# A change to a kernel

A Trainium2 kernel in Tile. Each change is traced through the code before it is run; then its result is given, and at the end why.

## The inputs

From the reference program:

~~~python
D_MODEL = 1024
BATCH = 1
SEQ = 512
DEPTH = 2
HEAD_DIM = 64
N_TOK_HEADS = 12
N_KV_HEADS = 3
GQA_GROUP = N_TOK_HEADS // N_KV_HEADS
N_MEM_HEADS = 4
N_MEM = 256
Q_W = N_TOK_HEADS * HEAD_DIM
KV_W = N_KV_HEADS * HEAD_DIM
QM_W = N_MEM_HEADS * HEAD_DIM
IN_W = Q_W + 2 * KV_W + QM_W
MIX_WIDTH = Q_W + QM_W
D_FF = -(-8 * D_MODEL // (3 * 256)) * 256
N_MIXERS = 3
BLOCK = 128
A_RADIUS = 128
C_GROUPS = ((128, 1), (512, 4), (2048, 16))
ROPE_THETA = 500000.0
ROPE_DIMS = HEAD_DIM // 4
AXIAL_THETA = 10000.0
GRID_W = 64
EPS = 1e-6
N_A = (DEPTH + 2) // N_MIXERS
N_B = (DEPTH + 1) // N_MIXERS
ATTN_SCALE = HEAD_DIM ** -0.5
kernel_name = 'hybrid_interleaved_window_axial_dilated_encoder'
_drawn_inputs = setup_inputs
def setup_inputs(seed: int = 0) -> dict:
    key = jax.random.key(seed)
    ks = jax.random.split(key, 14)
    nrm = jax.random.normal
    f32 = jnp.float32
    return {
        'x': nrm(ks[0], (BATCH, SEQ, D_MODEL), f32),
        'mem': nrm(ks[1], (BATCH, N_MEM, D_MODEL), f32),
        'mem_norm_g': 1.0 + 0.02 * nrm(ks[2], (D_MODEL,), f32),
        'w_in': nrm(ks[3], (DEPTH, D_MODEL, IN_W), f32) * D_MODEL ** -0.5,
        'w_mem_kv': nrm(ks[4], (DEPTH, D_MODEL, 2 * QM_W), f32) * D_MODEL ** -0.5,
        'w_o': nrm(ks[5], (DEPTH, MIX_WIDTH, D_MODEL), f32) * MIX_WIDTH ** -0.5,
        'g_mix_pre': 1.0 + 0.02 * nrm(ks[6], (DEPTH, D_MODEL), f32),
        'g_mix_post': 1.0 + 0.02 * nrm(ks[7], (DEPTH, D_MODEL), f32),
        'attn_sink': 0.5 * nrm(ks[8], (N_A, N_TOK_HEADS), f32),
        'qk_norm_g': 1.0 + 0.02 * nrm(ks[9], (N_B, 2, HEAD_DIM), f32),
        'w_gate_up': nrm(ks[10], (DEPTH, D_MODEL, 2 * D_FF), f32) * D_MODEL ** -0.5,
        'w_down': nrm(ks[11], (DEPTH, D_FF, D_MODEL), f32) * D_FF ** -0.5,
        'g_ffn_pre': 1.0 + 0.02 * nrm(ks[12], (DEPTH, D_MODEL), f32),
        'g_ffn_post': 1.0 + 0.02 * nrm(ks[13], (DEPTH, D_MODEL), f32),
    }
def setup_inputs(seed=0):
    import zlib
    import numpy as np
    out = dict(_drawn_inputs(seed))
    spreads = {}
    factors = {'mem_norm_g': 4.064,
     'attn_sink': 64.0,
     'qk_norm_g': 8.0,
     'g_ffn_pre': 2.764,
     'g_ffn_post': 3.769}
    for name, (base, spread) in spreads.items():
        noise = np.random.default_rng([zlib.crc32(name.encode()), seed]).standard_normal(out[name].shape)
        drawn = base * np.exp(spread * noise) if base else spread * noise
        out[name] = __import__('jax').numpy.asarray(drawn.astype(out[name].dtype))
    for name, factor in factors.items():
        out[name] = (out[name] * factor).astype(out[name].dtype)
    return out
~~~

## The kernel

This version passes the check below. Parts that the changes do not touch are left out, as marked.

~~~python
import bisect
import itertools
from contextlib import ExitStack
import numpy as np
import concourse.bass as bass
from concourse import mybir
F32 = mybir.dt.float32
F32R = mybir.dt.float32r
AF = mybir.ActivationFunctionType
OP = mybir.AluOpType
AX = mybir.AxisListType
P = 128
S = 512
NT = S // P
D = 1024
KD = D // P
DEPTH = 2
NH = 12
NG = 3
NMH = 4
HD = 64
NMEM = 256
DFF = 2816
NF = DFF // P
EPS = 1e-6
NPART = 2
WPART = 2
BIG = 1e37
LOTS = ((0, 8), (8, 14), (14, 22))
PACE = [{'lag': 1.692, 'vlag': 0.479, 'jstep': 0.213, 'kstep': 0.375, 'klag': 0.742, 'qoff': [0.212, 0.126, 0.099], 'qlag': 1.02, 'late': 0.252, 'moff': -0.235, 'mdur': 0.562, 'mlag': 0.697, 'kw': [1, 0, 2, 0], 'mw': [2, 1, 1, 0], 'qw': [1, 0, 0, 1, 3, 3, 3, 3], 'hoff': 1.262, 'ow': 10.288, 'ox': 14.385, 'od': 0.906, 'hstep': 0.872, 'hlag': 1.742, 'hjstep': 0.135, 'hvlag': 0.751, 'owm': [3, 3, 3, 3, 3, 2, 0, 1], 'q0step': 0.27, 'q0off': -0.032, 'q0lag': 0.919, 'm0off': -0.078, 'm0dur': 0.002, 'm0lead': 1.887, 'mlead': 1.201, 'qlead': 0.921, 'q0lead': 1.555, 'qstep': 1.002, 'tw': [0, 0, 0, 1, 0, 1, 0, 0], 'h2off': 0}, {'lag': 1.824, 'vlag': 0.535, 'jstep': 0.218, 'kstep': 0.777, 'klag': 1.715, 'qoff': [-0.027, -0.162, -0.027], 'qlag': 1.189, 'late': 2.15, 'moff': -0.088, 'mdur': 0.384, 'mlag': 1.205, 'kw': [0, 0, 0, 0], 'mw': [2, 2, 0, 3], 'qw': [1, 0, 0, 0, 0, 3, 1, 1], 'hoff': 0, 'ow': 12.899, 'ox': 15.498, 'od': 0.513, 'hstep': 0.946, 'hlag': 1.847, 'hjstep': 0.295, 'hvlag': 0.568, 'owm': [3, 3, 3, 0, 3, 2, 0, 3], 'q0step': 0.718, 'q0off': -0.018, 'q0lag': 1.136, 'm0off': -1.059, 'm0dur': 0.171, 'm0lead': 2.465, 'mlead': 3.162, 'qlead': 1.895, 'q0lead': 1.42, 'qstep': 0.998, 'tw': [0, 1, 2, 3, 1, 0, 1, 0], 'h2off': 0.016}]
def _unit_layout(w, k0, nk, c0, nc_):
    v = w[k0 * P:(k0 + nk) * P, c0:c0 + nc_].reshape(nk, P, nc_)
    return v.transpose(1, 0, 2).reshape(P, nk * nc_)
AXIAL = np.concatenate([np.arange(0, 16), np.arange(32, 48), np.arange(16, 32), np.arange(48, 64)])
def _pack(w_in, w_mem_kv, w_o, w_gate_up, w_down):
    wkv = np.empty((DEPTH, 4, P, 768), np.float32)
    wq = np.empty((DEPTH, 4, 2, P, 1024), np.float32)
    wm = np.empty((DEPTH, 4, P, 1024), np.float32)
    wo = np.empty((DEPTH, 2, KD // 2, P, 1024), np.float32)
    wgu = np.empty((DEPTH, NF, 2, P, 1024), np.float32)
    wd = np.empty((DEPTH, 2, NF // 2, P, 1024), np.float32)
    qk = NH * HD + NG * HD
    cols = (np.arange(0, qk, HD)[:, None] + AXIAL[None, :]).reshape(-1)
    w_in = w_in.copy()
# ... lines 45 to 61 left out
    return dict(wkv=wkv, wq=wq, wm=wm, wo=wo, wgu=wgu, wd=wd)
# ... lines 63 to 69 left out
    def tab(pos, n, theta):
        e = (np.arange(0, n, 2, dtype=np.float32) / np.float32(n)).astype(np.float64)
        inv = (np.float64(theta) ** -e).astype(np.float32)
        ang = (pos.astype(np.float32)[:, None] * inv[None, :]).astype(np.float64)
        return np.cos(ang).astype(np.float32), np.sin(ang).astype(np.float32)
# ... lines 75 to 83 left out
def _rows(ap, n):
    return bass.AP(tensor=ap.tensor, offset=ap.offset, ap=[[0, P], [1, n]])
class Forms:
    def __init__(self, trunk, keep, tmp, hp):
        self.tr, self.nc = trunk, trunk.nc
        two = lambda pool, k, tag: [pool.tile([P, k, 256], F32R, tag=f"{tag}{z}", name=tag, bufs=1) for z in range(2)]
        self.a1, self.a22, self.a21 = two(keep, KD, "a1"), two(keep, 4, "a22"), two(tmp, 4, "a21")
        self.as1 = tmp.tile([P, KD, 256], F32, tag="as1", name="as1", bufs=1)
        self.tmp, self.hp, self.s, self.left = tmp, hp, None, []
    def new_s(self):
        sf = [[self.hp.tile([P, 4, S], F32R, tag=f"h{q}{z}", name="sf", bufs=1) for z in range(2)] for q in range(2)]
        self.s = {n: [sf[i // 2][z][:, :, i % 2 * 256:i % 2 * 256 + 256] for z in range(2)]
                  for i, n in enumerate(("nS1", "S2", "S3", "S4"))}
    def plain(self, z, k, q):
        return self.a1[z][:, k] if q == 0 else (self.a21, self.a22)[k // 4][z][:, k % 4]
    def form(self, name, z, k):
        if name in ("A11", "A12"):
            return self.a1[z][:, k + 4 * (name == "A12")]
        return self.a22[z][:, k] if name == "A22" else self.s[name][z][:, k]
    def turn(self, t, h):
# ... lines 104 to 107 left out
        for b in range(2):
            tp = tr.ps.tile([P, 4, P], F32, tag="t", name="tp", bufs=2)
# ... lines 110 to 125 left out
    def finish(self):
        tr, v = self.tr, self.nc.vector
        for c, a21, s1 in self.left:
            s2, s3, s4 = [self.temp(f"s{i}") for i in (2, 3, 4)]
            v.scalar_tensor_tensor(s2, s1, -1.0, self.as1[:, :4, c], op0=OP.mult, op1=OP.subtract)
            v.tensor_sub(s3, self.as1[:, :4, c], a21)
            v.scalar_tensor_tensor(s4, s2, -1.0, self.as1[:, 4:, c], op0=OP.mult, op1=OP.subtract)
            for n, x in (("S2", s2), ("nS1", s1), ("S3", s3), ("S4", s4)):
                tr.split(self.s[n][0][:, :, c], self.s[n][1][:, :, c], x)
    def temp(self, tag, n=1):
        return self.tmp.tile([P, 4, P], F32, tag="t" + tag, name=tag, bufs=n)
class Trunk:
    def __init__(self, tc, a):
        self.tc, self.nc, self.a = tc, tc.nc, a
    def pool(self, stack, name, side="left", **kw):
        return stack.enter_context(self.tc.tile_pool(name=name, bufs=1, side=side, reuse_waits="tile", **kw))
    def psum(self, stack, name):
        return stack.enter_context(self.tc.tile_pool(name=name, bufs=1, space=bass.MemoryType.PSUM,
                                                      reuse_waits="tile"))
    def unit(self, src, side=0, pool=None, parts=1, put=None, x=0, dst=None, key=None):
        nc, n = self.nc, src.shape[-1]
        def load():
            raw = self.wraw.tile([P, 1024], F32, tag="raw", name="raw", bufs=3)
            hi, lo = [(pool or self.whl).tile([P, 1024], F32R, tag=z, name=f"w{z}", bufs=4) for z in ("hi", "lo")]
            nc.sync.dma_start(raw[:, :n], src)
            return raw, hi, lo
        def part(t, c0, c1):
            raw, hi, lo = t
            self.split(hi[:, c0:c1], lo[:, c0:c1], raw[:, c0:c1], side)
        if put is None:
            t = load()
            for z in range(parts):
                part(t, z * n // parts, (z + 1) * n // parts)
            return t[1:]
        box = []
        def first():
            box.append(load())
            dst[key] = box[0][1:]
            part(box[0], 0, n // NPART)
        put(x, first)
        for z in range(1, NPART):
            put(x + z / 4, lambda z=z: part(box[0], z * n // NPART, (z + 1) * n // NPART))
    def side(self, l, key, u):
        return PACE[l][key][u]
    def mm3(self, out, lh, ll, rh, rl, first, last):
        mm = self.nc.tensor.matmul
        mm(out, lh, rh, start=first, stop=False)
        mm(out, lh, rl, start=False, stop=False)
        mm(out, ll, rh, start=False, stop=last)
    def split(self, hi, lo, src, pool=0):
        nc = self.nc
        if pool & 2:
            nc.gpsimd.tensor_scalar(hi, src, 1.0, 1.0, op0=OP.mult, op1=OP.mult)
        else:
            nc.scalar.activation(hi, src, AF.Copy)
        if pool & 1:
            nc.gpsimd.tensor_tensor(lo, src, hi.bitcast(F32), op=OP.subtract)
        else:
            nc.vector.tensor_sub(lo, src, hi.bitcast(F32))
    def split_scaled(self, hi, lo, src, r):
        self.nc.scalar.activation(hi, src, AF.Copy, scale=r)
        self.nc.vector.scalar_tensor_tensor(lo, src, r, hi.bitcast(F32), op0=OP.mult, op1=OP.subtract)
    def rstd(self, r, ss, n):
        g = self.nc.gpsimd
        g.tensor_scalar(r, ss, 1.0 / n, EPS, op0=OP.mult, op1=OP.add)
        g.tensor_tensor(r, r, self.mhalf[:, :r.shape[1]], op=OP.pow)
    def mean_square(self, x, ss, scratch):
        self.nc.scalar.activation(scratch, x, AF.Square, scale=D ** -0.5, accum_out=ss)
    def first_half(self, ss):
        e = self.small.tile([P, 1], F32, tag="e", name="e", bufs=8)
        self.nc.gpsimd.tensor_scalar(e, ss, 1.0, EPS, op0=OP.mult, op1=OP.add)
        return e
    def rstd2(self, r, e, ss):
        g = self.nc.gpsimd
        g.tensor_tensor(r, e, ss, op=OP.add)
        g.tensor_tensor(r, r, self.mhalf[:, :1], op=OP.pow)
    def norm_pool(self, stack):
        self.npool = self.pool(stack, "norm", side="right")
    def gain(self, src, tag):
        g = self.npool.tile([P, D], F32, tag=tag, name="gain", bufs=1)
        self.nc.sync.dma_start(g, _rows(src, D))
        return g
    def pre_norm(self, xt, g, his, los, t, scratch, nq=4, rs=None, h=None, parts=1):
        nc = self.nc
        if h is None:
            h = self.hbuf.tile([P, D], F32, tag="h", name="h", bufs=2)
        ss = self.small.tile([P, 2], F32, tag="ss", name="ss", bufs=4)
        r = rs[:, t:t + 1] if rs is not None else self.small.tile([P, 1], F32, tag="r", name="r", bufs=4)
# ... lines 214 to 225 left out
        def turn():
            for b in range(2):
                tp = self.ps.tile([P, 4, P], F32, tag="t", name="tp", bufs=2)
                for k in range(4):
                    nc.tensor.transpose(tp[:, k], h[:, (4 * b + k) * P:(4 * b + k + 1) * P], self.ident)
                k0 = 4 * b
                sl = (slice(None), slice(k0 % nq, k0 % nq + 4), slice(t * P, (t + 1) * P))
                self.split(his[k0 // nq][sl], los[k0 // nq][sl], tp)
        return turn
    def scale_rows(self, rs):
        self.rs = rs
        self.rq = self.small.tile([P, NT], F32, tag="rq", name="rq", bufs=2)
        self.nc.gpsimd.tensor_scalar(self.rq, rs, -(HD ** -0.5), 1.0, op0=OP.mult, op1=OP.mult)
    def new_rs(self):
        return self.small.tile([P, NT], F32, tag="rs", name="rs", bufs=3)
    def bank(self):
        tag, bufs = (("acc", 2), ("acc", 2), ("s", 3), ("s", 3), ("s", 3), ("pv", 1))[self.nbank % 6]
        self.nbank += 1
        return self.ps.tile([P, 512], F32, tag=tag, name="ps", bufs=bufs)
    def new_hT(self):
        self.hT = [[self.hp.tile([P, 4, S], F32R, tag=f"h{q}{z}", name="hT", bufs=1) for q in range(2)]
                   for z in range(2)]
        return self.hT
    def ready(self, key):
        if key in self.late:
            self.late.pop(key)()
    def hslice(self, z, k, c0, c1):
        return self.hT[z][k // 4][:, k % 4, c0:c1]
    def mem_pieces(self, l, mk, put, x0, dx, lag, xw):
        w, ps = {}, []
        for u in range(4):
            self.unit(self.a["wm"][l, u], self.side(l, "mw", u), put=put, x=xw[u], dst=w, key=u)
        def prod(u, m):
            if u == 0:
                ps.append(self.ps.tile([P, 512], F32, tag="s", name="ps", bufs=3))
            for k in (2 * u, 2 * u + 1):
                ms = (slice(None), k, slice(m * P, (m + 1) * P))
                c = slice((k % 2) * 512, (k % 2) * 512 + 512)
                self.mm3(ps[m], self.mT[:, 0][ms], self.mT[:, 1][ms], w[u][0][:, c], w[u][1][:, c],
                         k == 0, k == KD - 1)
            if u < 3:
                return
            kv = ps[m].rearrange("p (z h d) -> p z h d", z=2, d=HD)
            k2 = self.core.tile([P, 4, 3 * HD], F32R, tag="q2", name="k2", bufs=3)
            r = self.rm[:, m:m + 1]
            self.split_scaled(k2[:, :, :HD], k2[:, :, HD:P], kv[:, 0], r)
            self.again(k2)
            self.split_scaled(mk["v"][:, m, :, :HD], mk["v"][:, m, :, HD:], kv[:, 1], r)
            put(x0[3] + dx[3] + m * dx[3] / 2 + lag, lambda: self.keys(k2, mk["a"], mk["b"], m, 4))
        for u in range(4):
            for m in range(2):
                put(x0[u] + m * dx[u] / 2, lambda u=u, m=m: prod(u, m))
    def again(self, k2):
        self.nc.gpsimd.tensor_scalar(k2[:, :, P:], k2[:, :, :HD].bitcast(F32), 1.0, 1.0, op0=OP.mult, op1=OP.mult)
    def keys(self, k2, ka, kb, t, n):
        nc = self.nc
        tp = self.ps.tile([P, 4, P], F32, tag="t", name="tp", bufs=2)
        for h in range(n):
            nc.tensor.transpose(tp[:, h].bitcast(F32R), k2[:, h, :P], self.identr)
        c = slice(t * P, (t + 1) * P)
        nc.scalar.activation(ka[:, :, c], tp[:, :n], AF.Copy)
        tp = self.ps.tile([P, 4, P], F32, tag="t", name="tp", bufs=2)
        for h in range(n):
            nc.tensor.transpose(tp[:, h].bitcast(F32R), k2[:, h, HD:], self.identr)
        nc.vector.tensor_copy(kb[:, :, c], tp[:, :n])
    def rope_a(self, x, t, n):
        v = self.nc.vector
        tmp = self.core.tile([P, 4, 16], F32, tag="rt", name="rt", bufs=2)
        cs, sn = self.ropet[:, 0, t], self.ropet[:, 1, t]
        v.tensor_mul(tmp[:, :n, 0:8], x[:, :n, 8:16], sn[:, None, 0:8].to_broadcast([P, n, 8]))
        v.tensor_mul(tmp[:, :n, 8:16], x[:, :n, 0:8], sn[:, None, 8:16].to_broadcast([P, n, 8]))
        v.tensor_mul(x[:, :n, 0:16], x[:, :n, 0:16], cs[:, None, :].to_broadcast([P, n, 16]))
        v.tensor_add(x[:, :n, 0:16], x[:, :n, 0:16], tmp[:, :n])
    def rope_b(self, x, t, n, z):
        nc = self.nc
        v = nc.vector
        sq = self.core.tile([P, 4, HD], F32, tag="rt", name="sq", bufs=2)
        ss = self.small.tile([P, 4], F32, tag="ss4", name="ss4", bufs=2)
        nc.scalar.activation(sq[:, :n], x[:, :n], AF.Square)
        v.tensor_reduce(ss[:, :n], sq[:, :n], axis=AX.X, op=OP.add)
        r = self.small.tile([P, 4], F32, tag=f"r4{z}", name="r4", bufs=2 if z else 12)
# ... lines 307 to 309 left out
        tmp = self.core.tile([P, 4, HD], F32, tag="rt", name="rt", bufs=2)
# ... lines 311 to 317 left out
    def rope(self, l, x, t, n, z):
        return self.rope_a(x, t, n) if l == 0 else self.rope_b(x, t, n, z)
    def kv_pieces(self, l):
        nc = self.nc
        self.ka = self.core.tile([P, NG, S], F32R, name="ka", tag="ka")
        self.kb = self.core.tile([P, NG, S], F32R, name="kb", tag="kb")
        self.vs = self.core.tile([P, NT, NG, P], F32R, name="vs", tag="vs")
        w = self.wkv if l == 0 else [self.unit(self.a["wkv"][l, u], side=self.side(l, "kw", u)) for u in range(4)]
        def prod(t, st, u):
            self.ready(t)
            if u == 0:
                st["ps"] = self.ps.tile([P, 512], F32, tag="acc", name="ps", bufs=2)
            ps = st["ps"]
            for k in (2 * u, 2 * u + 1):
                c = slice((k % 2) * 384, (k % 2) * 384 + 384)
                self.mm3(ps[:, :384], self.hslice(0, k, t * P, t * P + P), self.hslice(1, k, t * P, t * P + P),
                         w[u][0][:, c], w[u][1][:, c], k == 0, k == KD - 1)
            if u == 3:
                kv = ps[:, :384].rearrange("p (z h d) -> p z h d", z=2, d=HD)
                r = self.rs[:, t:t + 1]
                self.split_scaled(self.vs[:, t, :, :HD], self.vs[:, t, :, HD:], kv[:, 1], r)
                kx = self.core.tile([P, 4, HD], F32, tag="qx", name="kx", bufs=3)
                ins = nc.scalar.activation(kx[:, :NG], kv[:, 0], AF.Copy, scale=r).ins
                if l:
                    with self.tc.issue_after(ins):
                        z, ks = t // 2, slice(t % 2 * 4, t % 2 * 4 + 4)
                        nc.sync.dma_start(self.mT[:, z, ks].bitcast(F32), self.spill[:, z, ks])
                self.rope(l, kx, t, NG, 1)
                st["k2"] = self.core.tile([P, 4, 3 * HD], F32R, tag="q2", name="k2", bufs=3)
                self.split(st["k2"][:, :NG, :HD], st["k2"][:, :NG, HD:P], kx[:, :NG])
                self.again(st["k2"][:, :NG])
# ... lines 349 to 354 left out
    def q_pieces(self, l, c, qTs, put, x0, lead):
# ... lines 356 to 360 left out
        def prod(t, st, u):
            self.ready(t)
            if c not in qTs:
                qTs[c] = self.core.tile([P, 4, S], F32R, tag="qT", name="qT", bufs=2)
            if u == 0:
                st["ps"] = self.ps.tile([P, 512], F32, tag="acc", name="ps", bufs=2)
            ps = st["ps"]
            for k in (2 * u, 2 * u + 1):
                cs = slice((k % 4) * 256, (k % 4) * 256 + 256)
                self.mm3(ps[:, :256], self.hslice(0, k, t * P, t * P + P), self.hslice(1, k, t * P, t * P + P),
                         w[k // 4][0][:, cs], w[k // 4][1][:, cs], k == 0, k == KD - 1)
            if u == 3:
                qx = self.core.tile([P, 4, HD], F32, tag="qx", name="qx", bufs=3)
                q = ps[:, :256].rearrange("p (h d) -> p h d", d=HD)
                if l == 1 and c < 3:
                    nc.scalar.activation(qx, q, AF.Copy, scale=self.rs[:, t:t + 1])
                else:
                    nc.scalar.activation(qx, q, AF.Copy, scale=self.rq[:, t:t + 1])
                if c < 3:
                    self.rq4[c, t] = self.rope(l, qx, t, 4, 0)
                st["q2"] = self.core.tile([P, 4, 3 * HD], F32R, tag="q2", name="q2", bufs=3)
                self.split(st["q2"][:, :, :HD], st["q2"][:, :, HD:P], qx)
        def stage(t, st):
            if c:
                tp = self.ps.tile([P, 4, P], F32, tag="acc", name="tp", bufs=2)
            else:
                tp = self.ps.tile([P, 4, P], F32, tag="t", name="tp", bufs=2)
            for h in range(4):
                nc.tensor.transpose(tp[:, h].bitcast(F32R), st["q2"][:, h, :P], self.identr)
            nc.scalar.activation(qTs[c][:, :, t * P:(t + 1) * P], tp, AF.Copy)
        out = []
        for t in range(NT):
            st = {}
            out.append(([lambda t=t, st=st, u=u: prod(t, st, u) for u in range(4)],
                        lambda t=t, st=st: stage(t, st)))
        return out
    def score(self, hd, i):
        nc = self.nc
        nk, sink = hd["nk"], hd["sink"]
        if i == 0:
            hd["rng"] = [(max(0, z - 1), min(NT, z + 2)) if sink is not None else (0, nk) for z in range(NT)]
            hd["nm"] = self.small.tile([P, 4], F32, tag="nm", name="nm", bufs=4)
            hd["den"] = self.small.tile([P, 4], F32, tag="den", name="den", bufs=4)
# ... lines 404 to 407 left out
        s = self.ps.tile([P, 512], F32, tag="s", name="s", bufs=3)
# ... lines 409 to 411 left out
        p = self.core.tile([P, self.pbufs[0]], F32, tag="p", name="p", bufs=self.pbufs[1])
        src = s
        if sink is not None:
            off = (k0 - i + 1) * P
            nc.vector.tensor_tensor_reduce(p[:, :n], s[:, :n], self.mask[:, off:off + n], scale=1.0,
# ... lines 417 to 419 left out
        else:
            nc.vector.tensor_reduce(nm[:, i:i + 1], s[:, :n], axis=AX.X, op=OP.max if hd["norm"] else OP.min)
        bias, scale = nm[:, i:i + 1], -1.0
        if hd["norm"]:
            r = self.rq4[hd["hg"] // 4, i][:, hd["hg"] % 4:hd["hg"] % 4 + 1]
            bias, scale = self.small.tile([P, 1], F32, tag="nb", name="nb", bufs=6), r
            nc.vector.tensor_scalar(bias, nm[:, i:i + 1], r, -1.0, op0=OP.mult, op1=OP.mult)
        nc.scalar.activation(p[:, :n], src[:, :n], AF.Exp, bias=bias, scale=scale, accum_out=den[:, i:i + 1])
        hd["p"].append(p)
        if i == NT - 1:
            self.normalise(hd)
    def score_mem(self, hd, i):
        nc = self.nc
        if i == 0:
            hd["rng"] = [(0, 2)] * NT
            hd["nm"] = self.small.tile([P, 4], F32, tag="nm", name="nm", bufs=4)
            hd["den"] = self.small.tile([P, 4], F32, tag="den", name="den", bufs=4)
            hd["p"] = []
        nm, den = hd["nm"], hd["den"]
        s = self.ps.tile([P, 2, NMEM], F32, tag="s", name="s", bufs=3)
# ... lines 440 to 444 left out
        for z in range(2):
            p = self.core.tile([P, self.pbufs[0]], F32, tag="p", name="p", bufs=self.pbufs[1])
            nc.scalar.activation(p[:, :NMEM], s[:, z], AF.Exp, bias=nm[:, i + z:i + z + 1], scale=-1.0,
                                 accum_out=den[:, i + z:i + z + 1])
            hd["p"].append(p)
        if i == 2:
            self.normalise(hd)
    def normalise(self, hd):
        nc, sink, nm, den = self.nc, hd["sink"], hd["nm"], hd["den"]
        rd = self.small.tile([P, 4], F32, tag="rd", name="rd", bufs=4)
        if sink is not None:
            es = self.small.tile([P, 4], F32, tag="es", name="es", bufs=3)
            nc.scalar.activation(es, nm, AF.Exp, bias=self.sink[:, sink:sink + 1], scale=1.0)
            nc.vector.tensor_add(den, den, es)
        nc.vector.reciprocal(rd, den)
        for z, (k0, k1) in enumerate(hd["rng"]):
            n = (k1 - k0) * P
            self.pooled = nc.gpsimd.tensor_scalar(hd["p"][z][:, :n], hd["p"][z][:, :n], rd[:, z:z + 1], 1.0,
                                                  op0=OP.mult, op1=OP.mult)
    def turn(self, hd, j):
# ... lines 465 to 467 left out
        tp = self.ps.tile([P, 4, P], F32, tag="t", name="tp", bufs=2)
# ... lines 469 to 471 left out
        th = self.core.tile([P, 4, P], F32R, tag="th", name="th", bufs=4)
        tl = self.core.tile([P, 4, P], F32R, tag="tl", name="tl", bufs=4)
# ... lines 474 to 476 left out
    def value(self, hd, j):
        nc = self.nc
        if j == 0:
            hd["o"] = self.ps.tile([P, S], F32, tag="pv", name="o", bufs=1)
# ... lines 481 to 490 left out
        tmp = self.core.tile([P, S], F32, tag="tmp", name="tmp", bufs=2)
        nc.scalar.activation(tmp[here], o[there], AF.Copy)
        nc.vector.tensor_add(self.tok[here, hg // 2], o[here], tmp[here])
    def consts(self, glob, tmp):
        nc, a = self.nc, self.a
        self.ropet = glob.tile([P, 2, NT, 16], F32, name="ropet")
        nc.gpsimd.dma_start(self.ropet.rearrange("p a t d -> p (a t d)"), a["ropea"])
        self.sink = glob.tile([P, NH], F32, name="sink")
        self.nsink = glob.tile([P, NH], F32, name="nsink")
        nc.gpsimd.dma_start(self.sink, _rows(a["attn_sink"], NH))
        nc.gpsimd.tensor_scalar(self.nsink, self.sink, -1.0, 1.0, op0=OP.mult, op1=OP.mult)
        rt = tmp.tile([P, 2, NT, HD], F32, name="ropeb")
        nc.gpsimd.dma_start(rt.rearrange("p a t d -> p (a t d)"), a["ropeb"])
        g = tmp.tile([P, 2, HD], F32, name="qkg")
        nc.gpsimd.dma_start(g.rearrange("p z d -> p (z d)"), _rows(a["qk_norm_g"], 2 * HD))
        nc.gpsimd.tensor_scalar(g[:, 0], g[:, 0], HD ** -0.5, 1.0, op0=OP.mult, op1=OP.mult)
        self.gt = glob.tile([P, 2, 2, NT, HD], F32, name="gt")
# ... lines 508 to 513 left out
    def mixer(self, l, mkp, late, tokp):
        nc = self.nc
        pc = PACE[l]
        if l == 0:
            self.mask = self.core.tile([P, 3 * P], F32, name="mask", tag="mask")
# ... lines 519 to 521 left out
        self.rq4 = {}
        def put(x, f):
            bisect.insort(items, (x, next(count), f), key=lambda z: (-z[0], -z[1]))
        def lay(tiles, x0, dx, lag, due):
            for t, (prods, last) in enumerate(tiles):
                for u, f in enumerate(prods):
                    put(x0 + (t + u / len(prods)) * dx, f)
                put(min(x0 + (t + 1) * dx + lag, due(t) - 0.001), last)
        def keys():
            for m in range(2):
                self.ready(("m", m))
            mk.update({z: mkp.tile([P, NMH, NMEM], F32R, name=f"km{z}", tag=f"km{z}", bufs=1) for z in "ab"})
            mk["v"] = mkp.tile([P, 2, NMH, P], F32R, name="vm", tag="vm", bufs=1)
        def tok():
            if l == 0:
                nc.sync.dma_start(self.spill, self.mT.bitcast(F32))
            self.tok = tokp.tile([P, KD, S], F32, tag="tok", name="tok", bufs=1)
        def heads():
            for hg in range(NH + NMH):
                c, h = divmod(hg, 4)
                hd = dict(hg=hg, norm=l == 1 and c < 3, q=lambda c=c, h=h: qT[c][:, h], sink=hg if l == 0 and c < 3 else None)
                if c < 3:
                    hd.update(nk=NT, ka=lambda c=c: self.ka[:, c], kb=lambda c=c: self.kb[:, c],
                              v=lambda j, c=c: self.vs[:, j, c])
                else:
                    hd.update(nk=2, ka=lambda h=h: mk["a"][:, h], kb=lambda h=h: mk["b"][:, h],
                              v=lambda j, h=h: mk["v"][:, j, h])
                x0 = hg if c < 3 else NH + (hg - NH) * pc["hstep"]
                for i in range(0, NT, 1 if c < 3 else 2):
                    if c < 3:
                        put(x0 + i / 4, lambda hd=hd, i=i: self.score(hd, i))
                    else:
                        put(x0 + (i / 4 + pc["h2off"]) * pc["hstep"], lambda hd=hd, i=i: self.score_mem(hd, i))
                for j in range(hd["nk"]):
                    x = x0 + (pc["lag"] + j * pc["jstep"] if c < 3 else pc["hlag"] + j * pc["hjstep"])
                    put(x, lambda hd=hd, j=j: self.turn(hd, j))
                    put(x + pc["vlag" if c < 3 else "hvlag"], lambda hd=hd, j=j: self.value(hd, j))
# ... lines 559 to 561 left out
        self.late = late
        for z, key in enumerate(list(late)):
# ... lines 564 to 571 left out
        xw = [xm[0] - pc["m0lead"], xm[1] - pc["m0lead"] + 0.01, xm[2] - pc["mlead"], xm[3] - pc["mlead"] + 0.01]
# ... lines 573 to 577 left out
        xs = [max(2 * z + 1 + pc["lag"] + pc["vlag"] + 3 * pc["jstep"], 7 + 4 * pc["qstep"] + pc["qoff"][2] + pc["hoff"]) + 0.01
              for z in range(6)]
# ... lines 580 to 585 left out
    def post_norm(self, t, og, y, e, ss, gn, resid, dst, rs, h=None):
        nc = self.nc
        xt = self.npool.tile([P, D], F32, tag="x", name="xt", bufs=2)
        nc.sync.dma_start(xt, resid[t])
        r = self.small.tile([P, 1], F32, tag="ro", name="ro", bufs=4)
        self.rstd2(r, e, ss)
        for z in range(2):
            c = slice(512 * z, 512 * z + 512)
            nc.vector.scalar_tensor_tensor(y[:, c], og[z], r, xt[:, c], op0=OP.mult, op1=OP.add)
            if gn is None and t == NT - 1:
                nc.sync.dma_start(dst[t][:, c], y[:, c])
        if gn is not None or t < NT - 1:
            nc.sync.dma_start(dst[t], y)
        if gn is not None:
            return self.pre_norm(y, gn, self.hT and self.hT[0], self.hT and self.hT[1], t, xt, rs=rs, h=h)
    def junk(self):
        return self.npool.tile([P, 512], F32, tag="junk", name="junk", bufs=1)
    def prod(self, ps, get, nk, k, t, wu):
        c = slice((k % 2) * 512, (k % 2) * 512 + 512)
        self.mm3(ps, get(0, k, t), get(1, k, t), wu[0][:, c], wu[1][:, c], k == 0, k == nk - 1)
    def heads_out(self, l, put, xw, xs, x0, dx):
        self.nbank = 0
        self.wo, self.po, self.th = {}, [], {}
        for u in range(4):
            self.unit(self.a["wo"][l, 0, u], self.side(l, "owm", u), put=put, x=xw + u / 4, dst=self.wo, key=u)
        def part(k):
            if k % 4 == 0:
                self.th[k // 4] = [self.hp.tile([P, 4, S], F32R, tag=f"h{k // 4}{z}", name="th", bufs=1)
                                   for z in range(2)]
            self.split(self.th[k // 4][0][:, k % 4], self.th[k // 4][1][:, k % 4], self.tok[:, k],
                       self.side(l, "tw", k))
        def prod(k):
            if k == 0:
                self.po.extend(self.bank() for _ in range(2))
            for t in range(2):
                self.prod(self.po[t], self.heads, KD, k, t, self.wo[k // 2])
        for k in range(KD):
            put(xs[k], lambda k=k: part(k))
        for k in range(NH // 2):
            put(max(x0 + k * dx, xs[k] + 0.001), lambda k=k: prod(k))
    def heads(self, z, k, t):
        return self.th[k // 4][z][:, k % 4, t * P:(t + 1) * P]
    def mix_out(self, l, forms, resid, dst):
        a, nc = self.a, self.nc
        g, gn = self.gain(a["g_mix_post"][l], "gpost"), self.gain(a["g_ffn_pre"][l], "gpre")
        po = self.po + [self.bank() for _ in range(2)]
        w1 = []
        for u in range(4):
            for k in (2 * u, 2 * u + 1):
                for t in range(0 if k >= NH // 2 else 2, NT):
                    self.prod(po[t], self.heads, KD, k, t, self.wo[u])
            w1.append(self.unit(a["wo"][l, 1, u], parts=WPART, side=self.side(l, "owm", 4 + u)))
        ss, e, y = [], [], []
        for t in range(NT):
            ss.append(self.small.tile([P, 2], F32, tag="ss2", name="ss2", bufs=4))
            y.append(self.npool.tile([P, D], F32, tag=f"y{t}", name="y", bufs=1))
            self.mean_square(po[t], ss[t][:, 0:1], self.junk())
            e.append(self.first_half(ss[t][:, 0:1]))
            nc.vector.tensor_mul(y[t][:, :512], po[t], g[:, :512])
        late = {}
        for t in range(NT):
            ps = self.bank()
            for k in range(KD):
                if t == NT - 1 and k == KD // 2:
                    late.pop(1)()
                self.prod(ps, self.heads, KD, k, t, w1[k // 2])
            if t == 2:
                late.pop(0)()
            self.mean_square(ps, ss[t][:, 1:2], self.junk())
            nc.vector.tensor_mul(y[t][:, 512:], ps, g[:, 512:])
            h = self.npool.tile([P, D], F32, tag="h", name="h", bufs=2)
            self.post_norm(t, [y[t][:, 512 * z:512 * z + 512] for z in range(2)], y[t], e[t], ss[t][:, 1:2], gn, resid,
                           dst, None, h)
            late[t] = lambda t=t, h=h: forms.turn(t, h)
        return late
    def down(self, get, w, fs, c, o, head=None):
        nc = self.nc
        for h in range(2):
            ps = head["ps"] if h == 0 else [self.tagged(z) for z in ("s", "pv", "acc", "acc")]
            for u in range(len(fs) // 2):
                wu = head["w"] if (h, u) == (0, 0) else self.unit(w[h, fs[0] // 2 + u])
                for t in range(0 if h or u else 2, NT):
                    self.down_prod(ps[t], get, fs, u, t, wu)
# ... lines 669 to 674 left out
    def down_prod(self, ps, get, fs, u, t, wu):
        for z in range(2):
            k = 2 * u + z
            c = slice(z * 512, z * 512 + 512)
            self.mm3(ps, get(0, k, t), get(1, k, t), wu[0][:, c], wu[1][:, c], k == 0, k == len(fs) - 1)
    def tagged(self, tag):
        return self.ps.tile([P, 512], F32, tag=tag, name="ps", bufs={"acc": 2, "s": 3, "pv": 1, "t": 2}[tag])
    def ffn_out(self, get, w, fs, o, head, gpost, gpre, resid, dst, rs):
        nc = self.nc
        g = self.gain(gpost, "gpost")
        gn = self.gain(gpre, "gpre") if gpre is not None else None
        ss = self.small.tile([P, NT, 2], F32, tag="sso", name="sso", bufs=2)
        nu = len(fs) // 2
        def join(ps, t, h):
            c = slice(512 * h, 512 * h + 512)
            nc.vector.tensor_add(o[t][:, c], o[t][:, c], ps)
            self.mean_square(o[t][:, c], ss[:, t, h:h + 1], self.junk())
            if h == 0:
                e.append(self.first_half(ss[:, t, 0:1]))
            nc.vector.tensor_mul(o[t][:, c], o[t][:, c], g[:, c])
        e, ps = [], head["ps"]
        for u in range(nu):
            wu = head["w"] if u == 0 else self.unit(w[0, fs[0] // 2 + u])
            for t in range(0 if u else 2, NT):
                self.down_prod(ps[t], get, fs, u, t, wu)
        for t in range(NT):
            join(ps[t], t, 0)
        wu = [self.unit(w[1, fs[0] // 2 + u]) for u in range(nu)]
        if gn is not None:
            self.new_hT()
        late = {}
        for t in range(NT):
            ps = self.tagged(("s", "pv", "acc", "acc")[t])
            for u in range(nu):
                self.down_prod(ps, get, fs, u, t, wu[u])
            if gn is not None and t >= 2:
                late.pop(t - 2)()
            join(ps, t, 1)
            late[t] = self.post_norm(t, [o[t][:, 512 * z:512 * z + 512] for z in range(2)], o[t], e[t], ss[:, t, 1:2],
                                     gn, resid, dst, rs)
        if rs is not None:
            self.scale_rows(rs)
        return late
    def ffn(self, l, pools, forms, late, done):
        nc = self.nc
        f32r = lambda pool, shape, tag, n=1: pool.tile(shape, F32R, tag=tag, name=tag, bufs=n)
        F, o, gu, tmp = {}, [], pools["gu"], None
        w, raw, st = {}, {}, {}
        def units(f):
            w[f] = [self.unit(self.a["wgu"][l, f, b]) for b in range(2)]
        def plain(f, b, q, pg):
            c = slice(256 * q, 256 * q + 256)
            for k in range(KD):
                s = slice(k * P, (k + 1) * P)
                self.mm3(pg[b][:, c], w[f][b][0][:, s], w[f][b][1][:, s], forms.plain(0, k, q), forms.plain(1, k, q),
                         k == 0, k == KD - 1)
        def hidden(i):
            return [f32r(pools["f"], [P, S], f"f{z}{i}") for z in range(2)]
        def temp(tag, n=512):
            return tmp.tile([P, n], F32, tag=tag, name=tag, bufs=2 if n == 512 else 1)
        def act(f, pg):
            s = temp("s")
            nc.scalar.activation(s, pg[0], AF.Silu)
            nc.vector.tensor_mul(s, s, pg[1])
            F[f] = hidden(f)
            self.split(F[f][0], F[f][1], s)
        def pair(f, key, src, n=1024):
            hi, lo = [self.whl.tile([P, 1024], F32R, tag=z, name=f"w{z}", bufs=4) for z in ("hi", "lo")]
            self.split(hi[:, :n], lo[:, :n], src)
            st[f][key] = (hi, lo)
        def prep_a(f):
            st[f] = {}
            src = self.a["wgu"][l, f]
            ra = self.wraw.tile([P, 1024], F32, tag="raw", name="raw", bufs=3)
            nc.sync.dma_start(ra, src[0])
            raw[f] = ra
            pair(f, "a", ra)
        def load_b(f):
            src = self.a["wgu"][l, f]
            ru, rb = [gu.tile([P, 1024], F32, tag=z, name=z, bufs=2) for z in ("ru", "rb")]
            nc.sync.dma_start(rb, src[1])
            nc.vector.tensor_add(ru[:, :512], raw[f][:, :512], rb[:, :512])
            nc.vector.tensor_add(rb[:, :512], rb[:, :512], rb[:, 512:])
            st[f].update(ru=ru, rb=rb)
        def prep_c(f):
            ru, rb = st[f]["ru"], st[f]["rb"]
            nc.vector.tensor_add(ru[:, 512:], ru[:, :512], rb[:, 512:])
            pair(f, "c", ru)
        def prep_b(f):
            pair(f, "b", st[f]["rb"])
        def prep_d(f):
            nc.vector.tensor_add(raw[f][:, 512:], raw[f][:, 512:], st[f]["ru"][:, 512:])
            pair(f, "d", raw[f][:, 512:], 512)
        def seven(f, out, key, z, form, start):
            wh, wl = st[f][key]
            for k in range(4):
                s = slice((4 * z + k) * P, (4 * z + k + 1) * P)
                mm = nc.tensor.matmul
                rh, rl = forms.form(form, 0, k), forms.form(form, 1, k)
                mm(out, wh[:, s], rh, start=start and k == 0, stop=False, skip_group_check=True)
                mm(out, wl[:, s], rh, start=False, stop=False, skip_group_check=True)
                mm(out, wh[:, s], rl, start=False, stop=k == 3, skip_group_check=True)
        def copy(f, tag, src):
            st[f][tag] = temp(tag, 256)
            nc.scalar.activation(st[f][tag], src, AF.Copy)
        def p1(f):
            st[f]["x"] = self.tagged("s")[:, :256]
            seven(f, st[f]["x"], "a", 0, "A11", True)
            copy(f, "p1", st[f]["x"])
        def p2(f):
            z = self.tagged("acc")[:, :256]
            seven(f, z, "a", 1, "A12", True)
            s = st[f]["s"] = temp("s")
            nc.vector.tensor_add(s[:, :256], z, st[f]["p1"])
            nc.scalar.activation(s[:, :256], s[:, :256], AF.Silu)
# ... lines 790 to 841 left out
        o = [op.tile([P, D], F32, tag=f"o{t}", name="o", bufs=1) for t in range(NT)]
# ... lines 843 to 862 left out
            def first():
                head["w"] = self.unit(self.a["wd"][l][0, f0 // 2])
                head["ps"] = [self.tagged("acc"), self.tagged("acc")]
                self.down_prod(head["ps"][0], get, fs, 0, 0, head["w"])
            def second():
                self.down_prod(head["ps"][1], get, fs, 0, 1, head["w"])
                head["ps"] += [self.tagged("s"), self.tagged("s")]
# ... lines 870 to 876 left out
    def start(self, mkp):
        nc, a = self.nc, self.a
        late = {}
        with ExitStack() as st:
# ... lines 881 to 883 left out
            def rows(src, tag):
                xt = self.npool.tile([P, D], F32, tag=tag, name="xt", bufs=2)
                nc.sync.dma_start(xt, src)
                return xt
            def norm(xt, g, dst, t, r, h=None, parts=1):
                scr = tmp.tile([P, D], F32, tag="scr", name="scr", bufs=1)
                return self.pre_norm(xt, g, dst[0], dst[1], t, scr, nq=4 if h is None else KD, rs=r, h=h,
                                     parts=parts)
            xt = self.npool.tile([P, D], F32, tag="x", name="xt", bufs=2)
            g0 = self.npool.tile([P, D], F32, tag="gpre", name="gain", bufs=1)
# ... lines 894 to 904 left out
            for m in range(2):
                xt = rows(a["mem"][0, m * P:(m + 1) * P], "xy"[m])
                h = mkp.tile([P, D], F32, tag=("kma", "kmb")[m], name="mh", bufs=1)
                late["m", m] = norm(xt, gm, [[self.mT[:, 0]], [self.mT[:, 1]]], m, self.rm, h=h)
            self.consts(self.glob, tmp)
        return late
    def run(self):
        tc, nc, a = self.tc, self.nc, self.a
        with ExitStack() as top:
            top.enter_context(tc.manual_schedule(engines={mybir.EngineType.PE}))
            glob = self.glob = self.pool(top, "glob")
            self.small = self.pool(top, "small")
            self.wraw = self.pool(top, "wraw")
            self.whl = self.pool(top, "whl")
            self.ps, self.nbank = self.psum(top, "ps"), 0
            dram = top.enter_context(tc.tile_pool(name="dram", bufs=1, space=bass.MemoryType.DRAM))
            xs = [[dram.tile([P, D], F32, name=f"x{i}{t}", tag=f"x{i}{t}") for t in range(NT)] for i in range(3)]
            self.spill = dram.tile([P, 2, KD, NMEM], F32, name="smem", tag="smem")
            x0 = [a["x"][0, t * P:(t + 1) * P] for t in range(NT)]
            out = [a["out"][0, t * P:(t + 1) * P] for t in range(NT)]
            self.ident = glob.tile([P, P], F32, name="ident")
            nc.sync.dma_start(self.ident, a["ident"])
            self.identr = glob.tile([P, P], F32R, name="identr")
            nc.scalar.activation(self.identr, self.ident, AF.Copy)
            self.mhalf = glob.tile([P, 4], F32, name="mhalf")
# ... lines 930 to 936 left out
            for l in range(DEPTH):
# ... lines 938 to 942 left out
                self.mT = tokp.tile([P, 2, KD, NMEM], F32R, tag="tok", name="mT", bufs=1)
# ... lines 944 to 975 left out
def kernel(x, mem, mem_norm_g, w_in, w_mem_kv, w_o, g_mix_pre, g_mix_post, attn_sink,
# ... lines 977 to 989 left out
    for name, v in ins.items():
        arrays[f"in_{name}_dram"] = v
        aps[name] = nc.dram_tensor(f"in_{name}_dram", v.shape, mybir.dt.from_np(v.dtype), kind="ExternalInput").ap()
    aps["out"] = nc.dram_tensor("out_0_dram", (1, S, D), F32, kind="ExternalOutput").ap()
# ... lines 994 to 998 left out
~~~

## The check

Each version is built for the chip and then run in the instruction-level simulator with its race detector on. The run must end, and the outputs must be finite and agree with the reference within bounds. A version can fail by a data race, a semaphore race, a deadlock, NaN or inf, wrong values, a read of memory that it has not written, or a refusal by the build. The simulator fills memory that was never written with NaN and refuses most reads of bytes that still belong to an earlier tile. Tile gives a tile its slot at its first write; tiles of one tag take their slots in the order in which the code first writes them, while other ready work may be reordered; a deadlock over slots is found when the kernel is built.

## Change 1, to the kernel above

~~~diff
--- before.py
+++ after.py
@@ -26,8 +26,9 @@
 NPART = 2
 WPART = 2
 BIG = 1e37
+NFILL = 3
 LOTS = ((0, 8), (8, 14), (14, 22))
-PACE = [{'lag': 1.692, 'vlag': 0.479, 'jstep': 0.213, 'kstep': 0.375, 'klag': 0.742, 'qoff': [0.212, 0.126, 0.099], 'qlag': 1.02, 'late': 0.252, 'moff': -0.235, 'mdur': 0.562, 'mlag': 0.697, 'kw': [1, 0, 2, 0], 'mw': [2, 1, 1, 0], 'qw': [1, 0, 0, 1, 3, 3, 3, 3], 'hoff': 1.262, 'ow': 10.288, 'ox': 14.385, 'od': 0.906, 'hstep': 0.872, 'hlag': 1.742, 'hjstep': 0.135, 'hvlag': 0.751, 'owm': [3, 3, 3, 3, 3, 2, 0, 1], 'q0step': 0.27, 'q0off': -0.032, 'q0lag': 0.919, 'm0off': -0.078, 'm0dur': 0.002, 'm0lead': 1.887, 'mlead': 1.201, 'qlead': 0.921, 'q0lead': 1.555, 'qstep': 1.002, 'tw': [0, 0, 0, 1, 0, 1, 0, 0], 'h2off': 0}, {'lag': 1.824, 'vlag': 0.535, 'jstep': 0.218, 'kstep': 0.777, 'klag': 1.715, 'qoff': [-0.027, -0.162, -0.027], 'qlag': 1.189, 'late': 2.15, 'moff': -0.088, 'mdur': 0.384, 'mlag': 1.205, 'kw': [0, 0, 0, 0], 'mw': [2, 2, 0, 3], 'qw': [1, 0, 0, 0, 0, 3, 1, 1], 'hoff': 0, 'ow': 12.899, 'ox': 15.498, 'od': 0.513, 'hstep': 0.946, 'hlag': 1.847, 'hjstep': 0.295, 'hvlag': 0.568, 'owm': [3, 3, 3, 0, 3, 2, 0, 3], 'q0step': 0.718, 'q0off': -0.018, 'q0lag': 1.136, 'm0off': -1.059, 'm0dur': 0.171, 'm0lead': 2.465, 'mlead': 3.162, 'qlead': 1.895, 'q0lead': 1.42, 'qstep': 0.998, 'tw': [0, 1, 2, 3, 1, 0, 1, 0], 'h2off': 0.016}]
+PACE = [{'lag': 1.692, 'vlag': 0.479, 'jstep': 0.213, 'kstep': 0.375, 'klag': 0.742, 'qoff': [0.212, 0.126, 0.099], 'qlag': 1.02, 'late': 0.252, 'moff': -0.235, 'mdur': 0.562, 'mlag': 0.697, 'kw': [1, 0, 2, 0], 'mw': [2, 1, 1, 0], 'qw': [1, 0, 0, 1, 3, 3, 3, 3], 'hoff': 0, 'ow': [10.3, 10.8, 12.2, 13.2], 'ox': 11.4, 'od': 0.3, 'hstep': 0.872, 'hlag': 1.742, 'hjstep': 0.135, 'hvlag': 0.751, 'owm': [0, 0, 0, 0, 0, 0, 0, 0], 'q0step': 0.27, 'q0off': -0.032, 'q0lag': 0.919, 'm0off': -0.078, 'm0dur': 0.002, 'm0lead': 1.887, 'mlead': 1.201, 'qlead': 0.921, 'q0lead': 1.555, 'qstep': 1.002, 'tw': [0, 0, 0, 0, 0, 0, 0, 0], 'h2off': 0}, {'lag': 1.824, 'vlag': 0.535, 'jstep': 0.218, 'kstep': 0.777, 'klag': 1.715, 'qoff': [-0.027, -0.162, -0.027], 'qlag': 1.189, 'late': 2.15, 'moff': -0.088, 'mdur': 0.384, 'mlag': 1.205, 'kw': [0, 0, 0, 0], 'mw': [0, 0, 0, 0], 'qw': [0, 0, 0, 0, 0, 3, 1, 1], 'hoff': 0, 'ow': [10.2, 10.7, 12.2, 13.2], 'ox': 11.3, 'od': 0.3, 'hstep': 0.946, 'hlag': 1.847, 'hjstep': 0.295, 'hvlag': 0.568, 'owm': [0, 0, 0, 0, 0, 0, 0, 0], 'q0step': 0.718, 'q0off': -0.018, 'q0lag': 1.136, 'm0off': -1.059, 'm0dur': 0.171, 'm0lead': 2.465, 'mlead': 3.162, 'qlead': 1.895, 'q0lead': 1.42, 'qstep': 0.998, 'tw': [0, 0, 0, 0, 0, 0, 0, 0], 'h2off': 0.016}]
 def _unit_layout(w, k0, nk, c0, nc_):
     v = w[k0 * P:(k0 + nk) * P, c0:c0 + nc_].reshape(nk, P, nc_)
     return v.transpose(1, 0, 2).reshape(P, nk * nc_)
@@ -239,9 +240,8 @@
     def new_rs(self):
         return self.small.tile([P, NT], F32, tag="rs", name="rs", bufs=3)
     def bank(self):
-        tag, bufs = (("acc", 2), ("acc", 2), ("s", 3), ("s", 3), ("s", 3), ("pv", 1))[self.nbank % 6]
         self.nbank += 1
-        return self.ps.tile([P, 512], F32, tag=tag, name="ps", bufs=bufs)
+        return self.tagged(("acc", "acc", "s", "s", "s", "pv")[(self.nbank - 1) % 6])
     def new_hT(self):
         self.hT = [[self.hp.tile([P, 4, S], F32R, tag=f"h{q}{z}", name="hT", bufs=1) for q in range(2)]
                    for z in range(2)]
@@ -257,7 +257,7 @@
             self.unit(self.a["wm"][l, u], self.side(l, "mw", u), put=put, x=xw[u], dst=w, key=u)
         def prod(u, m):
             if u == 0:
-                ps.append(self.ps.tile([P, 512], F32, tag="s", name="ps", bufs=3))
+                ps.append(self.tagged("s"))
             for k in (2 * u, 2 * u + 1):
                 ms = (slice(None), k, slice(m * P, (m + 1) * P))
                 c = slice((k % 2) * 512, (k % 2) * 512 + 512)
@@ -322,7 +322,7 @@
         self.ka = self.core.tile([P, NG, S], F32R, name="ka", tag="ka")
         self.kb = self.core.tile([P, NG, S], F32R, name="kb", tag="kb")
         self.vs = self.core.tile([P, NT, NG, P], F32R, name="vs", tag="vs")
-        w = self.wkv if l == 0 else [self.unit(self.a["wkv"][l, u], side=self.side(l, "kw", u)) for u in range(4)]
+        w = self.wkv
         def prod(t, st, u):
             self.ready(t)
             if u == 0:
@@ -381,7 +381,7 @@
                 st["q2"] = self.core.tile([P, 4, 3 * HD], F32R, tag="q2", name="q2", bufs=3)
                 self.split(st["q2"][:, :, :HD], st["q2"][:, :, HD:P], qx)
         def stage(t, st):
-            if c:
+            if c and (c, t) not in ((3, 2), (3, 3)):
                 tp = self.ps.tile([P, 4, P], F32, tag="acc", name="tp", bufs=2)
             else:
                 tp = self.ps.tile([P, 4, P], F32, tag="t", name="tp", bufs=2)
@@ -405,7 +405,7 @@
         nm, den = hd["nm"], hd["den"]
         k0, k1 = hd["rng"][i]
         n = (k1 - k0) * P
-        s = self.ps.tile([P, 512], F32, tag="s", name="s", bufs=3)
+        s = self.tagged("s", "s")
         qi = hd["q"]()[:, i * P:(i + 1) * P]
         nc.tensor.matmul(s[:, :n], qi, hd["ka"]()[:, k0 * P:k1 * P], start=True, stop=False)
         nc.tensor.matmul(s[:, :n], qi, hd["kb"]()[:, k0 * P:k1 * P], start=False, stop=True)
@@ -436,7 +436,7 @@
             hd["den"] = self.small.tile([P, 4], F32, tag="den", name="den", bufs=4)
             hd["p"] = []
         nm, den = hd["nm"], hd["den"]
-        s = self.ps.tile([P, 2, NMEM], F32, tag="s", name="s", bufs=3)
+        s = self.tagged("s", "s").rearrange("p (z n) -> p z n", z=2)
         for z in range(2):
             qi = hd["q"]()[:, (i + z) * P:(i + z + 1) * P]
             nc.tensor.matmul(s[:, z], qi, hd["ka"](), start=True, stop=False)
@@ -607,32 +607,35 @@
         self.nbank = 0
         self.wo, self.po, self.th = {}, [], {}
         for u in range(4):
-            self.unit(self.a["wo"][l, 0, u], self.side(l, "owm", u), put=put, x=xw + u / 4, dst=self.wo, key=u)
+            self.unit(self.a["wo"][l, 0, u], self.side(l, "owm", u), put=put, x=xw[u], dst=self.wo, key=u)
         def part(k):
             if k % 4 == 0:
                 self.th[k // 4] = [self.hp.tile([P, 4, S], F32R, tag=f"h{k // 4}{z}", name="th", bufs=1)
                                    for z in range(2)]
             self.split(self.th[k // 4][0][:, k % 4], self.th[k // 4][1][:, k % 4], self.tok[:, k],
                        self.side(l, "tw", k))
-        def prod(k):
-            if k == 0:
-                self.po.extend(self.bank() for _ in range(2))
-            for t in range(2):
-                self.prod(self.po[t], self.heads, KD, k, t, self.wo[k // 2])
+        def prod(k, t):
+            if t == len(self.po):
+                self.po.append(self.bank())
+                if t == 2:
+                    self.held = self.turns.pop()
+            self.prod(self.po[t], self.heads, KD, k, t, self.wo[k // 2])
         for k in range(KD):
-            put(xs[k], lambda k=k: part(k))
+            put(max(xs[k], x0 + (NFILL * k - 1.5) * dx) if k < NH // 2 else xs[k], lambda k=k: part(k))
         for k in range(NH // 2):
-            put(max(x0 + k * dx, xs[k] + 0.001), lambda k=k: prod(k))
+            for t in range(NFILL):
+                put(max(x0 + (NFILL * k + t) * dx, xs[k] + 0.001 * (t + 1)), lambda k=k, t=t: prod(k, t))
     def heads(self, z, k, t):
         return self.th[k // 4][z][:, k % 4, t * P:(t + 1) * P]
     def mix_out(self, l, forms, resid, dst):
         a, nc = self.a, self.nc
         g, gn = self.gain(a["g_mix_post"][l], "gpost"), self.gain(a["g_ffn_pre"][l], "gpre")
-        po = self.po + [self.bank() for _ in range(2)]
+        po = self.po + [self.bank() for _ in range(NT - NFILL)]
+        self.turns.insert(0, self.held)
         w1 = []
         for u in range(4):
             for k in (2 * u, 2 * u + 1):
-                for t in range(0 if k >= NH // 2 else 2, NT):
+                for t in range(0 if k >= NH // 2 else NFILL, NT):
                     self.prod(po[t], self.heads, KD, k, t, self.wo[u])
             w1.append(self.unit(a["wo"][l, 1, u], parts=WPART, side=self.side(l, "owm", 4 + u)))
         ss, e, y = [], [], []
@@ -677,8 +680,11 @@
             k = 2 * u + z
             c = slice(z * 512, z * 512 + 512)
             self.mm3(ps, get(0, k, t), get(1, k, t), wu[0][:, c], wu[1][:, c], k == 0, k == len(fs) - 1)
-    def tagged(self, tag):
-        return self.ps.tile([P, 512], F32, tag=tag, name="ps", bufs={"acc": 2, "s": 3, "pv": 1, "t": 2}[tag])
+    def tagged(self, tag, name="ps"):
+        if tag == "s":
+            self.turns.append(self.turns.pop(0))
+            return self.ps.tile([P, 512], F32, tag=self.turns[-1], name=name, bufs=1)
+        return self.ps.tile([P, 512], F32, tag=tag, name=name, bufs={"acc": 2, "pv": 1, "t": 2}[tag])
     def ffn_out(self, get, w, fs, o, head, gpost, gpre, resid, dst, rs):
         nc = self.nc
         g = self.gain(gpost, "gpost")
@@ -709,6 +715,8 @@
                 self.down_prod(ps, get, fs, u, t, wu[u])
             if gn is not None and t >= 2:
                 late.pop(t - 2)()
+            if gn is not None and t == NT - 1:
+                self.wkv = [self.unit(self.a["wkv"][1, u]) for u in range(4)]
             join(ps, t, 1)
             late[t] = self.post_norm(t, [o[t][:, 512 * z:512 * z + 512] for z in range(2)], o[t], e[t], ss[:, t, 1:2],
                                      gn, resid, dst, rs)
@@ -916,7 +924,7 @@
             self.small = self.pool(top, "small")
             self.wraw = self.pool(top, "wraw")
             self.whl = self.pool(top, "whl")
-            self.ps, self.nbank = self.psum(top, "ps"), 0
+            self.ps, self.nbank, self.turns = self.psum(top, "ps"), 0, ["s0", "s1", "s2"]
             dram = top.enter_context(tc.tile_pool(name="dram", bufs=1, space=bass.MemoryType.DRAM))
             xs = [[dram.tile([P, D], F32, name=f"x{i}{t}", tag=f"x{i}{t}") for t in range(NT)] for i in range(3)]
             self.spill = dram.tile([P, 2, KD, NMEM], F32, name="smem", tag="smem")
~~~

### Trace

1. Hunks in order.
 - Constants: `NFILL = 3` is new. `PACE` gets new `hoff`, `ox`, `od`, `owm`, `tw`, and `ow` becomes a list of four. In layer 1 `mw` and `qw` also change.
 - `bank`: routes to `tagged`, same sequence acc, acc, s, s, s, pv.
 - `mem_pieces`, `score`, `score_mem`: the PSUM tile of tag `s` now comes from `tagged("s")`.
 - `kv_pieces`: uses `self.wkv` in both layers.
 - `stage`: tiles (3,2) and (3,3) use tag `t` instead of `acc`.
 - `heads_out`: `xw[u]`, `prod(k, t)` for three row tiles, and `self.held` taken out of `self.turns`.
 - `mix_out`: one further bank, and `held` put back.
 - `tagged`: tag `s` with 3 slots becomes `s0`, `s1`, `s2` with one slot each, in rotation.
 - `ffn_out`: loads `wkv[1]` at t = 3.
 - `run`: initialises `turns`.

2. PSUM space. Banks are acc 2, s0 to s2 3, pv 1, t 2, which is 8 of 8 at 2 KiB each. A leftover `tag="s", bufs=3` in an unprinted line would exceed this, but no printed line has one. `score_mem` views `[P, 512]` as `[P, 2, 256]`, the same bytes and shape as before.

3. Does `prod(k, t)` create each bank once?
 - Layer 0: `put(max(x0 + (3k+t)*dx, ...))` with 11.4 and 0.3 gives k=0 at 11.4, 11.7, 12.0; k=1 at 12.3, 12.6, 12.9; k=5 at 15.9, 16.2, 16.5.
 - `xs[0]` = max(3.81, 7+4.008+0.099)+0.01 = 11.117, so x0 rules there.
 - At (0,0) `len(po)` is 0, then 1, then 2. From (1,0) on the length is 3 and `t` is at most 2, so nothing more is created.
 - `bank` gives acc, acc, s. At the third, `tagged` moves its tag to the end and `self.turns.pop()` removes exactly that tag. Two tags remain for scores, so no later score can ask for the held bank.

4. `mix_out`. The call `[self.bank() for _ in range(1)]` has nbank 3, so it takes `s` from the two left. Then `insert(0, self.held)`.
 - `po[3]` runs all k from 0 with `k == 0` as start. `po[0..2]` resume at k = 6. Each accumulates 8 K-slices once.
 - The second half takes nbank 4 → `s`, which is the held tag, one slot, still `po[2]`. Its readers, `mean_square(po[t])` and `tensor_mul(y[t][:, :512], po[t], g...)`, come earlier in code and need only matmuls already issued. No cycle.
 - t=1 takes pv, t=2 and 3 take acc, after `po[0]` and `po[1]` were read.

5. Are the two acc banks held from 11.4 while anything else needs acc?
 - Chunk 3 projections start from 7.099 in layer 0, as the `xs` expression indicates. The last prod is at 7.099+3.75*1.002 = 10.86, before 11.4.
 - Stage (3,3) would fall near 12.1, or just before its due time, with both acc slots held until `mix_out`. That would be a cycle on acc, and `if c and (c, t) not in ((3, 2), (3, 3))` sends it to `t`. Stage (3,2) is near 11.13 and is on `t` as well. Stage (3,1) is near 10.12.
 - Layer 1: last prod near 10.72, x0 = 11.3, stage (3,1) near 10.16. This clears.

6. `th` shares tags `h0z`, `h1z` with `hT`. `part(0)` is at 11.117 in layer 0 and about 10.975 in layer 1, after the last `hT` matmul at 10.86 and 10.72. The writers wait for releases whose matmuls are already in the PE order. `part(4)` at x0+10.5*0.3 = 14.55 creates `th[1]`. `xs[6]` is computed in unprinted lines; head 13 finishes its value near 15.50, so `part(6)` should follow.

7. Token data. Head 2k+1 ends at 2k+1+2.81 in layer 0. k=5 gives 13.81; `part(5)` is at 15.45. Every `part(k)` is also before `prod(k, 0)` by at least 0.001: k=1 has 11.85 against 12.3.

8. Output weights. `dst[key]` is set at 10.3, 10.8, 12.2, 13.2 in layer 0; second parts follow by 0.25. First uses: `wo[0]` at 11.4, `wo[1]` (k=2) at 13.2, `wo[2]` (k=4) at 15.0, `wo[3]` in `mix_out`. At 10.3 two query pairs may still be live; two more fit in the four slots, and the others come after 10.86. The call passing `ow` is left out; the list fits `xw[u]`.

9. Early `wkv`. `ffn_out` calls four `unit`s at t = 3, after `self.down_prod(ps, get, fs, u, t, wu[u])` for the last tile. The four old pairs have all their readers issued, so each new pair gets a slot. `n` is 768 and the reads go to 384+384 = 768. `gn` is present only when a next layer exists, and layer 1 is that layer. The former `kw` for layer 1 was all zeros, same as the default side. Nothing printed between here and `kv_pieces` allocates from `whl`. Layer 0 already reads `self.wkv`, set outside the printed lines.

10. Can rotation block where three shared slots did not? `mem_pieces` creates `ps[0]` and `ps[1]` at u = 0 and finishes them at u = 3. With tags A, B, C, one score between takes C, and a second takes A, whose holder still needs later PE matmuls: a deadlock, if scores fall there.
 - The positions `xm` are in unprinted lines. Only offsets are known (`m0off` -0.078, `moff` -0.235, `mdur` 0.562).
 - If the old slots of `s` were taken from any free one, the old code allows more scores there than the new. If they were taken in turn, the old assignment equals the new until `held` is removed. The printed lines do not settle which. That the change gives `held` a tag of its own, instead of merely keeping an `s` tile, fits slots taken in turn.
 - Mixed holds in the unprinted part of `ffn` raise the same question. `down` is fine: two `s` for h=0, the third for h=1.

11. Engine rules. The side values become 0 in most places: ScalarE copy to F32R and VectorE subtraction, forms already used. No new operand reads PSUM from GPSIMD.

12. Weighing. Held bank, acc use, `th` reuse and weight slots all close on printed lines. The riskiest access is the third held `s` bank beside the running scores, closed by `self.held = self.turns.pop()`. The open risk is the pair of memory banks under strict rotation, a deadlock if it fails. The forecast is that the check passes.

Verdict before the run: it passes the check (chance of passing: 69 in 100).

### Result

The version passed the check. It also gave the right result on a Trainium2 chip.

## Why change 1 passed

A near version deadlocked:

~~~text
DeadlockException: Deadlock detected!
Tile tp_2257 (needed by I-2258, InstMatmult from kernel.py::389) is waiting for a slot of tag 'acc' of pool 'ps' (bufs=2); all of that tag's slots are held by ps_2180, ps_2199.
Tile whi_2634 (needed by I-2637, InstActivation from kernel.py::181) is waiting for a slot of tag 'hi' of pool 'whl' (bufs=4); all of that tag's slots are held by whi_2046, whi_2105, whi_2267, whi_2356.
Tile raw_2693 (needed by I-2696, InstDMACopy from kernel.py::151) is waiting for a slot of tag 'raw' (without tag= or offset=, a tile's tag is its name) of pool 'wraw' (bufs=3); all of that tag's slots are held by raw_2633, raw_2647, raw_2661.
[cut]
~~~

From that version to this one:

~~~diff
--- before.py
+++ after.py
@@ -382,5 +382,5 @@
                 self.split(st["q2"][:, :, :HD], st["q2"][:, :, HD:P], qx)
         def stage(t, st):
-            if c:
+            if c and (c, t) not in ((3, 2), (3, 3)):
                 tp = self.ps.tile([P, 4, P], F32, tag="acc", name="tp", bufs=2)
             else:
~~~

The tight place is tag `acc` of pool `ps`, which has two slots. `prod(k, t)` takes both for `po[0]` and `po[1]`, in layer 0 at 11.4 and 11.7. Their sums are not finished in the fill: `mix_out` adds k = 6 and 7, and only then do `mean_square(po[t])` and `tensor_mul` read them. The PE order is fixed by `manual_schedule`.

By the printed offsets, `stage(3, 3)` falls near 12.13 in layer 0 and 12.15 in layer 1, after both banks are taken. A transpose asking there for `acc` waits for a release that needs matmuls behind it in the PE order.

The line that prevents this is `if c and (c, t) not in ((3, 2), (3, 3))`, which sends those tiles to tag `t`. The near version has only `if c:`. Its message says `tp_2257`, needed by an `InstMatmult`, waits for `acc`, held by `ps_2180` and `ps_2199`. Counted from the second diff's header, line 389 is the transpose in `stage`. That the tile is that of `stage(3, 3)`, and the holders `po[0]` and `po[1]`, follows from the offsets; the message does not name them so. The `hi` and `raw` waits are likely knock-on.

The deciding rule is in the code and the message: a slot is not reused until its holder's last reader is past, and here that reader needs later PE work.

The trace in hindsight. The forecast was right. Step 5 decided it: it named the `acc` cycle and the condition that avoids it, although step 12 ranked the third held bank as riskier.

Step 5's times for chunk 3, step 6's `xs[6]` and its last `hT` use, step 8's passing of `ow`, and step 9's `gn` and `self.wkv` rest on left-out lines. Step 10's view that slots were taken in turn was a guess. The pass settles that the rotation in `tagged` builds without a deadlock here, and that the weight slots suffice. Whether exempting `(3, 2)` alone matters is not run; its printed offsets put it near 11.13, before 11.4.

To carry over. When an accumulation is moved earlier on a fixed PE order and holds every slot of a PSUM tag until a later phase, check each tile of that tag first written between its start and its last reader. Here one late transpose stage on `acc` was enough to deadlock the build.
